# A change to a kernel

A Trainium2 kernel in raw Bass. Each change is traced through the code before it is run; then its result is given, and at the end why.

## The inputs

From the reference program:

~~~python
D_MODEL = 2048
BATCH = 1
SEQ = 256
DEPTH = 2
N_MEM = 256
HEAD_DIM = 128
MEM_HEADS = 4
MEM_WIDTH = MEM_HEADS * HEAD_DIM
LRU_WIDTH = D_MODEL - MEM_WIDTH
LRU_BLOCKS = LRU_WIDTH // HEAD_DIM
CONV_WIDTH = 4
LRU_C = 8.0
DIL_GROUPS = ((128, 1), (512, 4), (2048, 16))
DIL_WIDTH = D_MODEL - MEM_WIDTH
DIL_HEADS = DIL_WIDTH // HEAD_DIM
HEADS_PER_GROUP = DIL_HEADS // len(DIL_GROUPS)
D_FF = -(-8 * D_MODEL // (3 * 256)) * 256
Q_BLOCK = 128
N_A = DEPTH // 2
N_B = DEPTH - N_A
RMS_EPS = 1e-6
NEG_INF = -1e30
kernel_name = "yoco_rglru_dilated_swa_hybrid"
_drawn_inputs = setup_inputs
def setup_inputs(seed: int = 0) -> dict:
    key = jax.random.key(seed)
    keys = iter(jax.random.split(key, 64))
    f32 = jnp.float32
    D = D_MODEL
    def nrm(shape, scale):
        return jax.random.normal(next(keys), shape, f32) * scale
    def gain(shape):
        return 1.0 + nrm(shape, 0.05)
    a0 = jax.random.uniform(next(keys), (N_A, LRU_WIDTH), f32, 0.9, 0.999)
    sig_l = a0 ** (1.0 / LRU_C)
    lam = jnp.log(sig_l) - jnp.log1p(-sig_l)
    return {
        "x": nrm((BATCH, SEQ, D), 1.0),
        "mem": nrm((BATCH, N_MEM, D), 1.0),
        "mem_norm_g": gain((D,)),
        "a_pre_mix_g": gain((N_A, D)),
        "a_post_mix_g": gain((N_A, D)),
        "a_pre_ffn_g": gain((N_A, D)),
        "a_post_ffn_g": gain((N_A, D)),
        "a_w_in": nrm((N_A, D, 2 * LRU_WIDTH + MEM_WIDTH), D ** -0.5),
        "a_conv_w": nrm((N_A, CONV_WIDTH, LRU_WIDTH), CONV_WIDTH ** -0.5),
        "a_conv_b": nrm((N_A, LRU_WIDTH), 0.02),
        "a_gate_a_w": nrm((N_A, LRU_BLOCKS, HEAD_DIM, HEAD_DIM), HEAD_DIM ** -0.5),
        "a_gate_a_b": nrm((N_A, LRU_WIDTH), 0.1),
        "a_gate_x_w": nrm((N_A, LRU_BLOCKS, HEAD_DIM, HEAD_DIM), HEAD_DIM ** -0.5),
        "a_gate_x_b": nrm((N_A, LRU_WIDTH), 0.1),
        "a_lambda": lam,
        "a_w_mem_kv": nrm((N_A, D, 2 * MEM_WIDTH), D ** -0.5),
        "a_w_out": nrm((N_A, LRU_WIDTH + MEM_WIDTH, D), (LRU_WIDTH + MEM_WIDTH) ** -0.5),
        "a_w_ffn_in": nrm((N_A, D, 2 * D_FF), D ** -0.5),
        "a_w_ffn_out": nrm((N_A, D_FF, D), D_FF ** -0.5),
        "kv_norm_g": gain((D,)),
        "w_kv_shared": nrm((D, 2 * DIL_WIDTH), D ** -0.5),
        "b_pre_mix_g": gain((N_B, D)),
        "b_post_mix_g": gain((N_B, D)),
        "b_pre_ffn_g": gain((N_B, D)),
        "b_post_ffn_g": gain((N_B, D)),
        "b_w_in": nrm((N_B, D, DIL_WIDTH + MEM_WIDTH), D ** -0.5),
        "b_w_mem_kv": nrm((N_B, D, 2 * MEM_WIDTH), D ** -0.5),
        "b_w_out": nrm((N_B, DIL_WIDTH + MEM_WIDTH, D), (DIL_WIDTH + MEM_WIDTH) ** -0.5),
        "b_w_ffn_in": nrm((N_B, D, 2 * D_FF), D ** -0.5),
        "b_w_ffn_out": nrm((N_B, D_FF, D), D_FF ** -0.5),
    }
def setup_inputs(seed=0):
    import zlib
    import numpy as np
    out = dict(_drawn_inputs(seed))
    spreads = {}
    factors = {'mem_norm_g': 3.181, 'a_gate_a_b': 2.701, 'a_gate_x_b': 3.347, 'kv_norm_g': 7.348}
    for name, (base, spread) in spreads.items():
        noise = np.random.default_rng([zlib.crc32(name.encode()), seed]).standard_normal(out[name].shape)
        drawn = base * np.exp(spread * noise) if base else spread * noise
        out[name] = __import__('jax').numpy.asarray(drawn.astype(out[name].dtype))
    for name, factor in factors.items():
        out[name] = (out[name] * factor).astype(out[name].dtype)
    return out
~~~

## The kernel

This version passes the check below. Parts that the changes do not touch are left out, as marked.

~~~python
from contextlib import ExitStack
import concourse.bass as bass
import numpy as np
from concourse import mybir
F32 = mybir.dt.float32
F32R = mybir.dt.float32r
ALU = mybir.AluOpType
ACT = mybir.ActivationFunctionType
AX = mybir.AxisListType
P = 128
D = 2048
SEQ = 256
N_MEM = 256
TT = SEQ // P
KT = D // P
# ... lines 16 to 19 left out
D_FF = 5632
FKT = D_FF // P
COLS = 512
FT = COLS // P
UK = 2
UNIT = UK * COLS
RING = 4
CU = KT // UK
FCU = FKT // UK
EPS = 1e-6
SCALE = float(P) ** -0.5
# ... lines 31 to 35 left out
ORDER_A = [12, 13, 14, 15] + list(range(12))
# ... lines 37 to 45 left out
UNIT0, CHUNK0 = {}, {}
# ... lines 47 to 52 left out
class Sems:
    def __init__(self, sem):
# ... lines 55 to 58 left out
        self.post_g_in = sem("post_g_in")
        self.out_stored = sem("out_stored")
# ... lines 61 to 68 stand in the diff
        self.rstd_ready = sem("rstd_ready")
        self.diag_ready = sem("diag_ready")
        self.spread_done = sem("spread_done")
        self.spread_ready = sem("spread_ready")
        self.h_new = sem("h_new")
        self.hn_ready = sem("hn_ready")
        self.tp_ready = sem("tp_ready")
        self.xhi_ready = sem("xhi_ready")
        self.xT_ready = sem("xT_ready")
# ... lines 78 to 118 left out
def units_by(c):
    for name, chunks, units in STAGES:
# ... lines 121 to 128 stand in the diff
        def sb(name, shape, dt=F32):
            return ctx.enter_context(nc.sbuf_tensor(name, shape, dt))
        S = Sems(lambda name: ctx.enter_context(nc.semaphore(name)))
        landed = [ctx.enter_context(nc.semaphore(f"landed{s}")) for s in range(RING)]
# ... lines 133 to 136 left out
        piece = sb("piece", [P, 2, TT * COLS])
        kv_B = sb("kv_B", [P, 2, HEADS_M * N_MEM])
        ident = sb("identity", [P, P])
# ... lines 140 to 142 left out
        gain = sb("gain", [P, 6, KT])
# ... lines 144 to 147 left out
        x_at = (nc.sbuf_base + 31) // 32 * 32
        sb("area", [P, (x_size + m_size) // 4])
        m_at = x_at + x_size
        def at(name, shape, offset, dt=F32):
            return nc.alloc_sbuf_tensor_at(name, shape, dt, offset=offset)
# ... lines 153 to 159 stand in the diff
        d_lo = at("d_lo", [P, HEADS_D, SEQ], x_at + 12288, F32R)
        mix_hi = at("mix_hi", [P, KT, SEQ], m_at, F32R)
        mix_lo = at("mix_lo", [P, KT, SEQ], m_at + half, F32R)
# ... lines 163 to 172 left out
        v_D = at("v_D", [P, TT, HEADS_D * P], o + 12288)
        q_D = at("q_D", [P, HEADS_D, SEQ], o + 24576)
        far = at("far", [P, GROUPS, 2 * P], o + 36864)
# ... lines 176 to 182 stand in the diff
            "p (a b) -> p a b", a=2)
        kv_flat = kv_B[:].rearrange("p a b -> p (a b)")
        small = piece[:].rearrange("p a b -> p (a b)")
# ... lines 186 to 190 left out
        gemm_ps = [ctx.enter_context(nc.psum_tensor(f"gemm_ps{i}", [P, 1024], F32)) for i in range(2)]
        side_ps = [ctx.enter_context(nc.psum_tensor(f"side_ps{i}", [P, 1024], F32)) for i in range(2)]
# ... lines 193 to 200 stand in the diff
            return st[:, 2 * n:2 * n + 2]
        def rstd(n):
            return st[:, 10 + 2 * n:12 + 2 * n]
        def y_ssq(layer_stage):
            return st[:, 32:40]
        def y_rstd():
            return st[:, 40:42]
        mx, nmx, zz, rz = st[:, 44:46], st[:, 46:48], st[:, 48:50], st[:, 50:52]
        tiny, one, scrap1 = st[:, 60:61], st[:, 61:62], st[:, 62:63]
        mem_in = [ctx.enter_context(nc.semaphore(f"mem_in{q}")) for q in range(4)]
# ... lines 211 to 216 left out
        def dil_pt_ps(g):
            return (side_ps[1][:, 512:896], side_ps[0][:, 0:384], side_ps[1][:, 0:384])[g]
        def dil_o_ps(g):
# ... lines 220 to 229 stand in the diff
                    sp.dma_start(raw[:, s, :], stream[bass.ds(i * RING + s, 1)].rearrange("a p n -> (a p) n")
# ... lines 231 to 237 stand in the diff
        def _(pool):
# ... lines 239 to 244 stand in the diff
                pool.dma_start(token_buffers(name)[1][:], post_g[n:n + 1, :].to_broadcast([P, D])
                               ).then_inc(S.post_g_in, 16)
                if name == "ffn_outA":
                    pool.wait_ge(S.unit_used, UNIT0["qmB"])
# ... lines 249 to 260 stand in the diff
                            end = last and k == UK - 1 and part == 2
                            if feature:
                                mm = pe.matmul(acc[:, t * SEQ:(t + 1) * SEQ], w_part[:, slot, w], a_part,
                                               start=begin and t % 2 == 0, stop=end, skip_group_check=True)
# ... lines 265 to 313 stand in the diff
                    pe.wait_ge(S.ones_set, 1)
                k = (0, None, 1, 2, 3)[n]
                pe.wait_ge(S.diag_ready, k + 1)
                for t in range(TT):
                    mm = pe.matmul(side_ps[0][:, t * P:(t + 1) * P], ones[:], diag[:, t, :], start=True, stop=True)
                mm.then_inc(S.spread_done, 1)
            def mem_head(layer, head, step):
# ... lines 321 to 323 left out
                if step == 0:
# ... lines 325 to 330 left out
                    for t in range(TT):
                        mm = pe.matmul(ps[:, t * N_MEM:(t + 1) * N_MEM], q[:, head, t * P:(t + 1) * P],
# ... lines 333 to 383 left out
            def dil_values(i):
# ... lines 385 to 388 left out
                for g in range(GROUPS):
# ... lines 390 to 392 left out
                    for k in range(2):
                        mm = pe.matmul(dil_o_ps(g)[:, P:SEQ], v_D[:, k, v], pt[:, (1 + k) * P:(2 + k) * P],
                                       start=k == 0, stop=k == 1)
                    mm.then_inc(S.dil_o, 1)
            def pair_of(c):
                return c % 2
# ... lines 399 to 401 left out
            x_acts, m_acts, mid_acts = tiles_of(xT_hi, xT_lo), tiles_of(mix_hi, mix_lo), tiles_of(mid_hi, mid_lo)
# ... lines 403 to 406 left out
            for c in range(4):
                def after(u, c=c):
# ... lines 409 to 416 stand in the diff
            pe.wait_ge(S.xT_ready, TURN0[2])
            chunk(u0, c0, u0, pair_of(c0), True, x_acts, k_all)
            for c in range(len(XG)):
                def after(u, c=c):
                    n = CU * c + u
# ... lines 422 to 430 stand in the diff
            def wait_mix_A(u):
                if u == 0:
                    pe.wait_ge(S.m_ready, HEADS_M)
                elif u % 2 == 0:
# ... lines 435 to 441 stand in the diff
                chunk(u0, c0, u0, pair_of(c0), True, x_acts, k_all, before=turns(norm))
                spread_rstd(norm)
# ... lines 444 to 448 left out
                u0, c0 = UNIT0[name], CHUNK0[name]
# ... lines 450 to 452 left out
                        pe.wait_ge(S.mid_lo_done, first_pair + u // 2 + 1)
# ... lines 454 to 460 stand in the diff
            spread_rstd(3)
            pe.wait_ge(S.xT_ready, TURN0[4])
            for c in range(9):
                def after(u, c=c):
# ... lines 465 to 473 left out
                u0, c0 = UNIT0["kB"] + CU * c, CHUNK0["kB"] + c
# ... lines 475 to 480 left out
            def last_trios(u):
                n = 9 * CU + u
                if n in DIL_O:
                    dil_values(DIL_O.index(n))
# ... lines 485 to 491 stand in the diff
            def split(n, slot, first_use=False):
                act.wait_ge(landed[slot], n_landed(n, slot))
                if not first_use:
                    act.wait_ge(S.unit_used, n + (1 - RING))
                act.activation(w_hi[:, slot, :], raw[:, slot, :], ACT.Copy).then_inc(S.hi_done, 1)
# ... lines 497 to 500 left out
            def split_range(n0, count):
                turns = count // RING if count > 2 * RING else 0
                if turns:
                    with act.Fori(0, turns) as i:
                        for u in range(RING):
                            split(i * RING + (n0 + u), (n0 + u) % RING)
                for n in range(n0 + turns * RING, n0 + count):
                    split(n, n % RING, n < RING)
            def norm_squares(n):
                src, _ = norm_plan(n)
                for t in range(TT):
                    if n + t:
                        act.wait_ge(S.sq_summed, TT * n + t)
                    if n == 0:
                        for q in range(4):
                            act.wait_ge(mem_in[q], 16)
# ... lines 517 to 523 stand in the diff
                                   ).then_inc(S.sq_summed, 1)
# ... lines 525 to 529 left out
            def x_rows(q):
# ... lines 531 to 560 stand in the diff
                act.wait_ge(S.unit_used, units_by(c + 1))
                act.activation(dst, gemm_ps[c % 2][:], ACT.Copy).then_inc(S.chunk_drained, 1)
            def drain_values(c, dst, n):
                act.wait_ge(S.unit_used, units_by(c + 1))
                for t in range(TT):
# ... lines 566 to 581 stand in the diff
                for t in range(TT):
                    ins = act.activation(piece[:, 0, t * N_MEM:(t + 1) * N_MEM],
                                         side_ps[0][:, t * N_MEM:(t + 1) * N_MEM], ACT.Exp,
                                         bias=nmx[:, t:t + 1], scale=SCALE, accum_out=zz[:, t:t + 1])
                ins.then_inc(S.att_exp, 1)
# ... lines 587 to 608 left out
            def decays(j):
# ... lines 610 to 614 left out
                for b in range(FT):
                    k = FT * j + b
                    act.activation(bb[:, b, :], rr[:, b, :], ACT.Tanh, scale=lc[:, 1, k:k + 1])
                    ins = act.activation(aa[:, b, :], rr[:, b, :], ACT.Exp, scale=lc[:, 0, k:k + 1])
# ... lines 619 to 625 left out
            def copy_xb(j, c):
# ... lines 627 to 629 left out
                act.activation(xbp[:, :, TAPS - 1:], gemm_ps[c % 2][:].rearrange("p (a b) -> p a b", a=FT), ACT.Copy
                               ).then_inc(S.chunk_drained, 1)
            def gelu(j, c):
                act.wait_ge(S.unit_used, units_by(c + 1))
                if j:
                    act.wait_ge(S.y_ready, j)
                act.activation(flat(ge[:]), gemm_ps[c % 2][:], ACT.Gelu_apprx_tanh).then_inc(S.chunk_drained, 1)
            act.dma_start(ident[:], ident_in).then_inc(S.consts_in, 16)
# ... lines 638 to 644 stand in the diff
            for n in range(CU, UNIT0["xg"]):
                split_range(n, 1)
                if n == 11:
                    copy_spread(0)
                    act.wait_ge(S.lru_abs, 1)
                    act.activation(lc[:, 2, :], lc[:, 2, :], ACT.Exp, scale=-1.0).then_inc(S.lru_ez, 1)
                if n == 12:
                    norm_squares(1)
                if n == 13:
# ... lines 654 to 661 stand in the diff
                    drain_values(3, v_B, 0)
            for n in range(7 * CU):
                split_range(UNIT0["xg"] + n, 1)
                if n == 3:
                    drain(CHUNK0["qmA"], flat(q_A[:]))
                if n % 2 == 0 and 6 <= n <= 28:
                    mem_react(0, n // 2 - 3)
                for c, (branch, j) in enumerate(XG):
                    if branch == "x" and n == LRU_AT[j]:
                        copy_xb(j, CHUNK0["xg"] + c)
# ... lines 672 to 684 stand in the diff
            def token_stage(name, units):
# ... lines 686 to 697 stand in the diff
                act.wait_ge(S.hid_ready, k)
                act.activation(flat(mid_hi[:, at_tile, :]), piece[:, 1, :], ACT.Copy).then_inc(S.mid_hi_done, 1)
            def ffn_in(layer):
                name = "ffn_in" + layer
                u0 = UNIT0[name]
# ... lines 703 to 736 left out
            for n in range(10 * CU):
# ... lines 738 to 747 left out
                if n - 4 in DIL_PT:
                    i = DIL_PT.index(n - 4)
                    for g in range(GROUPS):
                        act.wait_ge(S.dil_pt, GROUPS * i + g + 1)
                        act.activation(dPT[i][:, g * 384:(g + 1) * 384], dil_pt_ps(g), ACT.Copy).then_inc(S.dil_ptc, 1)
                if n - 4 in DIL_O:
                    i = DIL_O.index(n - 4)
                    for g in range(GROUPS):
                        act.wait_ge(S.dil_o, GROUPS * i + g + 1)
                        act.activation(d_hi[:, GROUPS * i + g, :], dil_o_ps(g), ACT.Copy).then_inc(S.d_hi, 1)
            token_stage("outB", CU)
            post_norm("outB", 6, 4, UNIT0["ffn_inB"])
# ... lines 760 to 766 stand in the diff
            steps = [0]
            def step(ins):
                steps[0] += 1
                ins.then_inc(S.dve_step, 1)
                dve.wait_ge(S.dve_step, steps[0])
            def split(n, slot):
                dve.wait_ge(S.hi_done, n + 1)
                dve.tensor_tensor(w_lo[:, slot, :], raw[:, slot, :], w_hi[:, slot, :].bitcast(F32), ALU.subtract
                                  ).then_inc(S.lo_done, 1)
            def split_range(n0, count):
                turns = count // RING if count > 2 * RING else 0
                if turns:
                    with dve.Fori(0, turns) as i:
                        for u in range(RING):
                            split(i * RING + (n0 + u), (n0 + u) % RING)
                for n in range(n0 + turns * RING, n0 + count):
                    split(n, n % RING)
            def lo_part(dst, whole, hi):
                return dve.tensor_tensor(dst, whole, hi, ALU.subtract)
            def variance(src):
                dve.tensor_scalar(st[:, 54:56], src, 1.0 / D, EPS, ALU.mult, ALU.add).then_inc(S.var_ready, 1)
            def norm_var(n):
                dve.wait_ge(S.sq_summed, TT * (n + 1))
# ... lines 790 to 793 left out
            def rstd_diag(n):
# ... lines 795 to 822 stand in the diff
                rstd_diag(n)
            def drain(c, dst):
                k = 1 if c < CHUNK0["qmA"] else 3
                dve.wait_ge(S.spread_ready, k)
                dve.wait_ge(S.unit_used, units_by(c + 1))
# ... lines 828 to 854 stand in the diff
                if stp == 0:
# ... lines 856 to 858 left out
                    dve.tensor_scalar(nmx, mx, -SCALE, None, ALU.mult).then_inc(S.att_mx, 1)
                    dve.wait_ge(S.att_exp, n + 1)
                    step(dve.reciprocal(rz, zz))
                    for t in range(TT):
                        p = piece[:, 0, t * N_MEM:(t + 1) * N_MEM]
                        ins = dve.tensor_scalar(p, p, rz[:, t:t + 1], None, ALU.mult)
# ... lines 865 to 908 left out
            def decay_constants():
# ... lines 910 to 922 left out
                step(dve.scalar_tensor_tensor(t, acc, 2.0, t, ALU.mult, ALU.add))
                step(dve.tensor_scalar(lc[:, 0, :], t, -LRU_C, None, ALU.mult))
# ... lines 925 to 931 stand in the diff
            lam = lr[:, 7, :]
            step(dve.tensor_scalar(lc[:, 7, :], lam, -1.0, None, ALU.mult))
            dve.tensor_tensor(lc[:, 2, :], lc[:, 7, :], lam, ALU.max).then_inc(S.lru_abs, 1)
            for n in range(CU, UNIT0["xg"]):
# ... lines 936 to 938 left out
                if n == 12:
# ... lines 940 to 947 stand in the diff
                    decay_constants()
            for n in range(7 * CU):
                split_range(UNIT0["xg"] + n, 1)
                if n % 2 == 0 and 6 <= n <= 28:
                    mem_react(0, n // 2 - 3)
# ... lines 953 to 963 stand in the diff
            def token_stage(name, units):
# ... lines 965 to 977 stand in the diff
                k0 = 11 * "AB".index(layer)
                def scaled(to, c, u):
                    dve.wait_ge(S.unit_used, u)
                    dve.tensor_tensor(piece[:, to, :].rearrange("p (a b) -> p a b", a=FT),
                                      gemm_ps[(c0 + to) % 2][:].rearrange("p (a b) -> p a b", a=FT),
                                      spread[:].unsqueeze(1).to_broadcast([P, FT, SEQ]), ALU.mult
                                      ).then_inc(S.chunk_drained, 1)
# ... lines 985 to 1044 left out
            for n in range(10 * CU):
# ... lines 1046 to 1050 left out
                for c in range(3):
                    if n == CU * (1 + c) + 3:
                        drain(CHUNK0["kB"] + c, kT_D[:, FT * c:FT * c + FT, :])
                    if n == CU * (4 + c) + 3:
                        drain(CHUNK0["qB"] + c, q_D[:, FT * c:FT * c + FT, :])
# ... lines 1056 to 1062 left out
                                ).then_inc(S.d_ready, 1)
            token_stage("outB", CU)
# ... lines 1065 to 1074 stand in the diff
        block = w[:, c:c + COLS].reshape(-1, P, COLS)[k_order]
        block = block.reshape(-1, UK, P, COLS).transpose(0, 2, 1, 3)
# ... lines 1077 to 1082 left out
def kernel(**inputs):
# ... lines 1084 to 1087 left out
    units = []
# ... lines 1089 to 1122 left out
~~~

## The check

Each version is built for the chip and then run in the instruction-level simulator with its race detector on. The run must end, and the outputs must be finite and agree with the reference within bounds. A version can fail by a data race, a semaphore race, a deadlock, NaN or inf, wrong values, a read of memory that it has not written, or a refusal by the build. The simulator fills memory that was never written with NaN and refuses most reads of bytes that still belong to an earlier tile. The race detector takes semaphore waits and drains, with what follows from them, as order. Queue order serves between TensorE's matmuls and transposes, except in the row-tile case below; on another engine it does not order a compute instruction's write after an earlier compute instruction's read, whatever the distance. It also counts as data races, when nothing orders them, two engines on one PSUM bank and 32-partition quadrant, reads included; two matmuls from different row tiles of one tiling mode into one bank and quadrant; and two Pool instructions in which different Q7 cores both read or both write the same 16 partitions, the cores being counted from each operand's start partition. A wait on an engine's compute instruction covers its earlier compute instructions. Most reads of SBUF or PSUM bytes last written under another tensor's name are refused, padding included.

## Change 1, to the kernel above

~~~diff
--- before.py
+++ after.py
@@ -61,8 +61,9 @@
         self.hi_done = sem("hi_done")
         self.lo_done = sem("lo_done")
         self.unit_used = sem("unit_used")
+        self.tile0_done = sem("tile0_done")
         self.chunk_drained = sem("chunk_drained")
-        self.y_scaled = sem("y_scaled")
+        self.y_squared = sem("y_squared")
         self.sq_summed = sem("sq_summed")
         self.var_ready = sem("var_ready")
         self.std_ready = sem("std_ready")
@@ -121,8 +122,9 @@
         if c <= CHUNK0[name] + chunks:
             return UNIT0[name] + units * (c - CHUNK0[name])
 NORM_GAINS = (1, 1, 1, 2, 1)
-GROUP0 = [4 * n for n in range(5)]
-TURN0 = [4 * sum(NORM_GAINS[:n]) for n in range(5)]
+GROUPS_N = KT // UK
+GROUP0 = [GROUPS_N * n for n in range(5)]
+TURN0 = [GROUPS_N * sum(NORM_GAINS[:n]) for n in range(5)]
 TOKEN_STAGES = ("outA", "ffn_outA", "outB", "ffn_outB")
 def build(nc, stream, x, mem, gains, lru, gate_w, post_g, dist, ident_in, out):
     with ExitStack() as ctx:
@@ -153,7 +155,8 @@
         half = KT * SEQ * 4
         xT_hi = at("xT_hi", [P, KT, SEQ], x_at, F32R)
         xT_lo = at("xT_lo", [P, KT, SEQ], x_at + half, F32R)
-        yg = at("yg", [P, 4, TT, COLS], x_at)
+        mem_rows = at("mem_rows", [P, 4, TT, COLS], x_at)
+        yg = at("yg", [P, GROUPS_N, TT, UK * P], x_at)
         pg = at("pg", [P, D], x_at + 16384)
         scrap = at("scrap", [P, D], x_at + 24576)
         d_hi = at("d_hi", [P, HEADS_D, SEQ], x_at, F32R)
@@ -176,7 +179,7 @@
         m_hi_B = at("m_hi_B", [P, HEADS_M, SEQ], o + 43008, F32R)
         m_lo_B = at("m_lo_B", [P, HEADS_M, SEQ], o + 47104, F32R)
         q_B = at("q_B", [P, HEADS_M, SEQ], o + 51200)
-        yg_B = at("yg_B", [P, 4, TT, COLS], m_at)
+        yg_B = at("yg_B", [P, GROUPS_N, TT, UK * P], m_at)
         pg_B = at("pg_B", [P, D], m_at + 16384)
         scrap_B = at("scrap_B", [P, D], m_at + 24576)
         kT_B, v_B = kv_B[:, 0, :].rearrange("p (a b) -> p a b", a=HEADS_M), kv_B[:, 1, :].rearrange(
@@ -193,8 +196,10 @@
         block = ctx.enter_context(nc.Block())
         def norm_plan(n):
             to_x, to_m = (xT_hi, xT_lo), (mix_hi, mix_lo)
-            return ((yg, ((0, *to_m),)), (h, ((1, *to_x),)), (h, ((2, *to_x),)),
+            return ((mem_rows, ((0, *to_m),)), (h, ((1, *to_x),)), (h, ((2, *to_x),)),
                     (h, ((4, *to_x), (3, *to_m))), (h, ((5, *to_x),)))[n]
+        def turned_ps(g):
+            return side_ps[g // 2 % 2][:, g % 2 * COLS:(g % 2 + 1) * COLS]
         def token_buffers(name):
             return (yg_B, pg_B, scrap_B) if name == "outB" else (yg, pg, scrap)
         def ssq(n):
@@ -220,10 +225,20 @@
             return (side_ps[0][:, 768:1024], side_ps[0][:, 0:256], side_ps[1][:, 0:256])[g]
         @block.sync
         def _(sp):
-            for s in range(RING):
-                cols = slice(s * COLS, (s + 1) * COLS)
-                sp.dma_start(yg[:, s, :, :], mem[:, cols].rearrange("(t p) n -> p t n", p=P)).then_inc(mem_in[s], 16)
+            def load_mem(q):
+                cols = slice(q * COLS, (q + 1) * COLS)
+                sp.dma_start(mem_rows[:, q, :, :], mem[:, cols].rearrange("(t p) n -> p t n", p=P)
+                             ).then_inc(mem_in[q], 16)
+            def load_unit(s):
                 sp.dma_start(raw[:, s, :], stream[s]).then_inc(landed[s], 16)
+            load_mem(0)
+            load_unit(0)
+            load_mem(1)
+            load_unit(1)
+            load_unit(2)
+            load_mem(2)
+            load_unit(3)
+            load_mem(3)
             with sp.Fori(1, N_UNITS // RING) as i:
                 for s in range(RING):
                     sp.wait_ge(S.lo_done, i * RING + (s + 1 - RING))
@@ -231,7 +246,7 @@
                                  ).then_inc(landed[s], 16)
             for q in range(4):
                 cols = slice(q * COLS, (q + 1) * COLS)
-                sp.wait_ge(S.h_new, 3 * 4 * TT + TT * (q + 1))
+                sp.wait_ge(S.h_new, 3 * GROUPS_N * TT + TT * (q + 1))
                 sp.dma_start(out[:, cols].rearrange("(t p) n -> p t n", p=P), h[:, :, cols]).then_inc(S.out_stored, 16)
             sp.wait_ge(S.out_stored, 16 * 4)
         @block.gpsimd
@@ -239,6 +254,7 @@
             pool.memset(ones[:], 1.0).then_inc(S.ones_set, 1)
             pool.dma_start(flat(lr[:]), lru).then_inc(S.lru_in, 16)
             pool.memset(xbp[:, :, 0:TAPS - 1], 0.0).then_inc(S.pads_zero, 1)
+            pool.wait_ge(S.unit_used, CU)
             pool.dma_start(flat(gw[:]), gate_w).then_inc(S.gates_in, 16)
             for n, name in enumerate(TOKEN_STAGES):
                 pool.wait_ge(S.unit_used, UNIT0[name])
@@ -249,12 +265,12 @@
                     pool.dma_start(flat(far[:]), dist).then_inc(S.far_in, 16)
         @block.tensor
         def _(pe):
-            def unit(n, slot, feature, acts, kts, first, last, pair):
+            def unit(n, slot, feature, acts, kts, first, last, pair, tiles):
                 acc = gemm_ps[pair]
                 pe.wait_ge(S.lo_done, n + 1)
                 for k, kt in enumerate(kts):
                     a_hi, a_lo = acts(kt)
-                    for t in range(FT if feature else TT):
+                    for t in tiles:
                         w = slice(k * COLS + (t * P if feature else 0), k * COLS + (t * P + P if feature else COLS))
                         for part, (w_part, a_part) in enumerate(((w_hi, a_hi), (w_hi, a_lo), (w_lo, a_hi))):
                             begin = first and k == 0 and part == 0
@@ -265,49 +281,57 @@
                             else:
                                 mm = pe.matmul(acc[:, t * COLS:(t + 1) * COLS], a_part[:, t * P:(t + 1) * P],
                                                w_part[:, slot, w], start=begin, stop=end)
-                mm.then_inc(S.unit_used, 1)
-            def chunk(n, c, base, pair, feature, acts, kts, before=None, after=None):
+                return mm
+            def chunk(n, c, base, pair, feature, acts, kts, before=None, after=None, tile0_first=False):
                 if not isinstance(c, int) or c >= 2:
                     pe.wait_ge(S.chunk_drained, c - 1)
                 units = len(kts) // UK
-                for u in range(units):
+                def products(u, tiles):
+                    return unit(n + u, (base + u) % RING, feature, acts, kts[UK * u:UK * u + UK], u == 0,
+                                u == units - 1, pair, tiles)
+                for u in range(units - 2 if tile0_first else units):
                     if before:
                         before(u)
-                    unit(n + u, (base + u) % RING, feature, acts, kts[UK * u:UK * u + UK], u == 0,
-                         u == units - 1, pair)
+                    products(u, range(FT if feature else TT)).then_inc(S.unit_used, 1)
                     if after:
                         after(u)
-            def turn_group(n, q):
+                if tile0_first:
+                    if before:
+                        before(units - 2)
+                        before(units - 1)
+                    products(units - 2, [0])
+                    products(units - 1, [0]).then_inc(S.tile0_done, 1)
+                    products(units - 2, [1]).then_inc(S.unit_used, 1)
+                    products(units - 1, [1]).then_inc(S.unit_used, 1)
+            def turn_group(n, g):
                 src, _ = norm_plan(n)
                 if n == 0:
-                    if q == 0:
+                    if g == 0:
                         pe.wait_ge(S.consts_in, 32)
-                    pe.wait_ge(mem_in[q], 16)
+                    pe.wait_ge(mem_in[g // 2], 16)
                 elif n == 1:
-                    pe.wait_ge(S.hn_ready, q + 1)
-                    if q == 0:
+                    pe.wait_ge(S.hn_ready, g // 2 + 1)
+                    if g == 0:
                         pe.wait_ge(S.spread_ready, 1)
                 else:
-                    pe.wait_ge(S.h_new, 4 * TT * (n - 2) + TT * (q + 1))
-                if GROUP0[n] + q >= 2:
-                    m, qq = (n, q - 2) if q >= 2 else (n - 1, q + 2)
-                    pe.wait_ge(S.xT_ready, TURN0[m] + NORM_GAINS[m] * (qq + 1))
-                for k in range(4):
+                    pe.wait_ge(S.h_new, TT * (GROUPS_N * (n - 2) + g + 1))
+                if GROUP0[n] + g >= 4:
+                    m, gg = (n, g - 4) if g >= 4 else (n - 1, g + 4)
+                    pe.wait_ge(S.xT_ready, TURN0[m] + NORM_GAINS[m] * (gg + 1))
+                for k in range(UK):
                     for t in range(TT):
-                        rows = (piece[:, q % 2, t * COLS + k * P:t * COLS + (k + 1) * P] if n == 1 else
-                                src[:, q, t, k * P:(k + 1) * P] if n == 0 else
-                                src[:, t, (4 * q + k) * P:(4 * q + k + 1) * P])
-                        tr = pe.transpose(side_ps[q % 2][:, k * SEQ + t * P:k * SEQ + (t + 1) * P], rows, ident[:])
+                        col = (UK * (g % 2) + k) * P
+                        rows = (piece[:, g // 2 % 2, t * COLS + col:t * COLS + col + P] if n == 1 else
+                                src[:, g // 2, t, col:col + P] if n == 0 else
+                                src[:, t, (UK * g + k) * P:(UK * g + k + 1) * P])
+                        tr = pe.transpose(turned_ps(g)[:, k * SEQ + t * P:k * SEQ + (t + 1) * P], rows, ident[:])
                 tr.then_inc(S.tp_ready, 1)
             def turns(n):
+                ahead = 2 if n else 1
                 def before(u):
-                    if u == 0:
-                        turn_group(n, 0)
-                        turn_group(n, 1)
-                    if u in (2, 4):
-                        turn_group(n, u // 2 + 1)
-                    if u % 2 == 0:
-                        pe.wait_ge(S.xT_ready, TURN0[n] + NORM_GAINS[n] * (u // 2) + 1)
+                    for g in range(0 if u == 0 else u + ahead, min(u + ahead + 1, GROUPS_N)):
+                        turn_group(n, g)
+                    pe.wait_ge(S.xT_ready, TURN0[n] + NORM_GAINS[n] * u + 1)
                 return before
             def spread_rstd(n):
                 if n == 0:
@@ -409,8 +433,8 @@
                     n = CU * c + u
                     if n == CU - 1:
                         spread_rstd(0)
-                    if n in (14, 16, 18, 20):
-                        turn_group(1, (n - 14) // 2)
+                    if 14 <= n < 14 + GROUPS_N:
+                        turn_group(1, n - 14)
                 chunk(CU * c, c, CU * c, pair_of(c), c % 2 == 0, m_acts, k_all, before=turns(0) if c == 0 else None,
                       after=after)
             u0, c0 = UNIT0["qmA"], CHUNK0["qmA"]
@@ -422,9 +446,9 @@
                     if n % 2 == 0 and 2 <= n <= 24:
                         mem_head(0, (n // 2 - 1) // 3, (n // 2 - 1) % 3)
                     for j, at_unit in enumerate(LRU_AT):
-                        if n == at_unit + 1:
+                        if n == at_unit + 2:
                             gates(j, 0)
-                        if n == at_unit + 3:
+                        if n == at_unit + 4:
                             gates(j, 1)
                 u0, c0 = UNIT0["xg"] + CU * c, CHUNK0["xg"] + c
                 chunk(u0, c0, u0, pair_of(c0), True, x_acts, k_all, after=after)
@@ -435,7 +459,8 @@
                     pe.wait_ge(S.y_ready, u // 2)
             for c in range(4):
                 u0, c0 = UNIT0["outA"] + CU * c, CHUNK0["outA"] + c
-                chunk(u0, c0, u0, pair_of(c0), False, m_acts, ORDER_A, before=wait_mix_A if c == 0 else None)
+                chunk(u0, c0, u0, pair_of(c0), False, m_acts, ORDER_A, before=wait_mix_A if c == 0 else None,
+                      tile0_first=True)
             def ffn(layer, norm):
                 name = "ffn_in" + layer
                 u0, c0 = UNIT0[name], CHUNK0[name]
@@ -454,7 +479,7 @@
                 with pe.Fori(0, 2) as i:
                     for c in range(2):
                         chunk(i * (2 * FCU) + (u0 + FCU * c), i * 2 + (c0 + c), u0 + FCU * c, pair_of(c0 + c), False,
-                              mid_acts, list(range(FKT)), before=wait_mid if c == 0 else None)
+                              mid_acts, list(range(FKT)), before=wait_mid if c == 0 else None, tile0_first=True)
             ffn("A", 2)
             u0, c0 = UNIT0["qmB"], CHUNK0["qmB"]
             chunk(u0, c0, u0, pair_of(c0), True, x_acts, k_all, before=turns(3))
@@ -485,7 +510,7 @@
             for c in range(4):
                 u0, c0 = UNIT0["outB"] + CU * c, CHUNK0["outB"] + c
                 chunk(u0, c0, u0, pair_of(c0), False, mix_B, ORDER_B, before=wait_mix_B if c == 0 else None,
-                      after=last_trios if c == 0 else None)
+                      after=last_trios if c == 0 else None, tile0_first=True)
             ffn("B", 4)
         @block.scalar
         def _(act):
@@ -517,7 +542,7 @@
                     elif n == 1:
                         act.wait_ge(S.x_in, 16)
                     else:
-                        act.wait_ge(S.h_new, 4 * TT * (n - 1))
+                        act.wait_ge(S.h_new, GROUPS_N * TT * (n - 1))
                     scraps, rows = ((small.rearrange("p (a b) -> p a b", a=4), src[:, :, t, :]) if n == 0 else
                                     (small, src[:, t, :]))
                     act.activation(scraps, rows, ACT.Square, accum_out=ssq(n)[:, t:t + 1]
@@ -531,30 +556,31 @@
                 if q == 0:
                     act.wait_ge(S.rstd_ready, 1)
                 if q >= 2:
-                    act.wait_ge(S.tp_ready, GROUP0[1] + q - 1)
+                    act.wait_ge(S.tp_ready, GROUP0[1] + 2 * (q - 1))
                 for t in range(TT):
                     ins = act.activation(piece[:, q % 2, t * COLS:(t + 1) * COLS], h[:, t, q * COLS:(q + 1) * COLS],
                                          ACT.Copy, scale=rstd(1)[:, t:t + 1])
                 ins.then_inc(S.hn_ready, 1)
-            def turned_hi(n, q):
+            def turned_hi(n, g):
                 _, targets = norm_plan(n)
-                act.wait_ge(S.tp_ready, GROUP0[n] + q + 1)
+                act.wait_ge(S.tp_ready, GROUP0[n] + g + 1)
                 for row, hi_to, _ in targets:
-                    for k in range(4):
-                        ins = act.activation(hi_to[:, 4 * q + k, :], side_ps[q % 2][:, k * SEQ:(k + 1) * SEQ], ACT.Copy,
-                                             scale=gain[:, row, 4 * q + k:4 * q + k + 1])
+                    for k in range(UK):
+                        kt = UK * g + k
+                        ins = act.activation(hi_to[:, kt, :], turned_ps(g)[:, k * SEQ:(k + 1) * SEQ], ACT.Copy,
+                                             scale=gain[:, row, kt:kt + 1])
                 ins.then_inc(S.xhi_ready, 1)
             def copy_spread(k):
                 act.wait_ge(S.spread_done, k + 1)
                 act.activation(spread[:], side_ps[0][:, 0:SEQ], ACT.Copy).then_inc(S.spread_ready, 1)
             def turned_chunk(n, k, u0):
-                turned_hi(n, 0)
-                turned_hi(n, 1)
-                split_range(u0 + 4, 1)
-                turned_hi(n, 2)
-                split_range(u0 + 5, 2)
-                turned_hi(n, 3)
-                split_range(u0 + 7, 1)
+                for g in range(GROUPS_N):
+                    if n == 0:
+                        split(g, g % RING, g < RING)
+                    turned_hi(n, g)
+                    if n and g in (0, 2, 3, 4, 5):
+                        u = u0 + (g + 2 if g else 3)
+                        split(u, u % RING)
                 norm_squares(n)
                 norm_std(k)
             def drain(c, dst):
@@ -566,16 +592,17 @@
                     ins = act.activation(dst[:, t, :], gemm_ps[c % 2][:, t * COLS:(t + 1) * COLS], ACT.Copy,
                                          scale=rstd(n)[:, t:t + 1])
                 ins.then_inc(S.chunk_drained, 1)
-            def y_squares(name, c):
+            def y_squares(name, c, t):
                 s = TOKEN_STAGES.index(name)
-                act.wait_ge(S.sq_summed, (s + 2) * TT)
-                act.wait_ge(S.chunk_drained, CHUNK0[name] + c)
-                for t in range(TT):
-                    act.wait_ge(S.y_scaled, TT * (4 * s + c) + t + 1)
-                    ins = act.activation(token_buffers(name)[2][:, t * COLS:(t + 1) * COLS],
-                                         gemm_ps[(CHUNK0[name] + c) % 2][:, t * COLS:(t + 1) * COLS],
-                                         ACT.Square, accum_out=y_ssq(name)[:, 2 * c + t:2 * c + t + 1])
-                ins.then_inc(S.chunk_drained, 1)
+                if t == 0:
+                    act.wait_ge(S.tile0_done, 4 * s + c + 1)
+                    if s + c:
+                        act.wait_ge(S.y_squared, TT * (4 * s + c))
+                else:
+                    act.wait_ge(S.unit_used, units_by(CHUNK0[name] + c + 1))
+                act.activation(token_buffers(name)[2][:, t * COLS:(t + 1) * COLS],
+                               gemm_ps[(CHUNK0[name] + c) % 2][:, t * COLS:(t + 1) * COLS], ACT.Square,
+                               accum_out=y_ssq(name)[:, 2 * c + t:2 * c + t + 1]).then_inc(S.y_squared, 1)
             def mem_softmax(layer, head):
                 n = HEADS_M * layer + head
                 act.wait_ge(S.att_mx, n + 1)
@@ -638,7 +665,6 @@
             act.dma_start(flat(gain[:]), gains).then_inc(S.consts_in, 16)
             act.wait_ge(S.one_set, 1)
             load_sqrt()
-            split_range(0, 4)
             act.wait_ge(S.consts_in, 32)
             turned_chunk(0, 0, 0)
             act.dma_start(h[:], x.rearrange("(t p) n -> p t n", p=P)).then_inc(S.x_in, 16)
@@ -654,8 +680,8 @@
                     norm_std(1)
                 if n in (14, 16, 18, 20):
                     x_rows((n - 14) // 2)
-                if n in (18, 20, 22, 24):
-                    turned_hi(1, (n - 18) // 2)
+                if 18 <= n < 18 + GROUPS_N:
+                    turned_hi(1, n - 18)
                 if n == 19:
                     drain_values(1, v_A, 0)
                 if n == 35:
@@ -672,13 +698,12 @@
                     if branch == "g" and n == CU * (c + 1) + 3:
                         gelu(j, CHUNK0["xg"] + c)
                 for j, at_unit in enumerate(LRU_AT):
-                    if n == at_unit + 5:
+                    if n == at_unit + 6:
                         gate_sigmoids(j, 0)
-                    if n == at_unit + 7:
+                    if n == at_unit + 8:
                         gate_sigmoids(j, 1)
-                    if n == at_unit + 8:
                         decays(j)
-                    if n == at_unit + 10:
+                    if n == at_unit + 11:
                         root(j)
                     if n == Y_AT[j]:
                         y_hi_part(j)
@@ -686,12 +711,15 @@
                 for c in range(1, 4):
                     n0 = UNIT0[name] + units * c
                     split_range(n0, 4)
-                    y_squares(name, c - 1)
+                    for t in range(TT):
+                        y_squares(name, c - 1, t)
                     split_range(n0 + 4, units - 4)
             def post_norm(name, k, norm, next_unit):
-                split_range(next_unit, 4)
                 load_sqrt()
-                y_squares(name, 3)
+                split_range(next_unit, 2)
+                y_squares(name, 3, 0)
+                split(next_unit + 2, (next_unit + 2) % RING)
+                y_squares(name, 3, 1)
                 norm_std(k)
                 turned_chunk(norm, k + 1, next_unit)
             def mid_hi_part(k, at_tile):
@@ -760,7 +788,8 @@
             ffn_in("B")
             token_stage("ffn_outB", FCU)
             load_sqrt()
-            y_squares("ffn_outB", 3)
+            for t in range(TT):
+                y_squares("ffn_outB", 3, t)
             norm_std(8)
         @block.vector
         def _(dve):
@@ -795,28 +824,31 @@
                 for t in range(TT):
                     ins = dve.tensor_scalar(diag[:, t, :], ident[:], rstd(n)[:, t:t + 1], None, ALU.mult)
                 ins.then_inc(S.diag_ready, 1)
-            def turned_lo(n, q):
+            def turned_lo(n, g):
                 _, targets = norm_plan(n)
-                dve.wait_ge(S.xhi_ready, GROUP0[n] + q + 1)
+                dve.wait_ge(S.xhi_ready, GROUP0[n] + g + 1)
                 for row, hi_to, lo_to in targets:
-                    for k in range(4):
-                        ins = dve.scalar_tensor_tensor(lo_to[:, 4 * q + k, :], side_ps[q % 2][:, k * SEQ:(k + 1) * SEQ],
-                                                       gain[:, row, 4 * q + k:4 * q + k + 1],
-                                                       hi_to[:, 4 * q + k, :].bitcast(F32), ALU.mult, ALU.subtract)
+                    for k in range(UK):
+                        kt = UK * g + k
+                        ins = dve.scalar_tensor_tensor(lo_to[:, kt, :], turned_ps(g)[:, k * SEQ:(k + 1) * SEQ],
+                                                       gain[:, row, kt:kt + 1], hi_to[:, kt, :].bitcast(F32), ALU.mult,
+                                                       ALU.subtract)
                     ins.then_inc(S.xT_ready, 1)
-            def turned_chunk(n, k, u0, h_rows=None):
-                h_rows = h_rows or (lambda q: None)
-                h_rows(0)
-                h_rows(1)
-                turned_lo(n, 0)
-                h_rows(2)
-                turned_lo(n, 1)
-                h_rows(3)
-                split_range(u0 + 4, 1)
-                turned_lo(n, 2)
-                split_range(u0 + 5, 2)
-                turned_lo(n, 3)
-                split_range(u0 + 7, 1)
+            def turned_chunk(n, k, u0, name=None):
+                for g in range(3 if n else 0):
+                    residual(name, g)
+                for g in range(GROUPS_N):
+                    if n == 0:
+                        split(g, g % RING)
+                    turned_lo(n, g)
+                    if n and g == 0:
+                        y_scale(name, 3, 1)
+                        dve.wait_ge(S.chunk_drained, CHUNK0[name] + 4)
+                    if n and g in (0, 2, 3, 4, 5):
+                        u = u0 + (g + 2 if g else 3)
+                        split(u, u % RING)
+                    if n and g + 3 < GROUPS_N:
+                        residual(name, g + 3)
                 norm_var(n)
                 dve.wait_ge(S.std_ready, k + 1)
                 step(dve.reciprocal(rstd(n), st[:, 56:58]))
@@ -828,27 +860,34 @@
                 dve.tensor_tensor(dst, gemm_ps[c % 2][:].rearrange("p (a b) -> p a b", a=FT),
                                   spread[:].unsqueeze(1).to_broadcast([P, FT, SEQ]), ALU.mult
                                   ).then_inc(S.chunk_drained, 1)
-            def y_scale(name, c):
+            def y_scale(name, c, t):
                 s = TOKEN_STAGES.index(name)
-                cc = CHUNK0[name] + c
                 y_to, g, _ = token_buffers(name)
-                dve.wait_ge(S.unit_used, units_by(cc + 1))
                 dve.wait_ge(S.post_g_in, 16 * (s + 1))
-                cols = slice(c * COLS, (c + 1) * COLS)
-                for t in range(TT):
-                    dve.tensor_tensor(y_to[:, c, t, :], gemm_ps[cc % 2][:, t * COLS:(t + 1) * COLS], g[:, cols],
-                                      ALU.mult).then_inc(S.y_scaled, 1)
+                dve.wait_ge(S.y_squared, TT * (4 * s + c) + t + 1)
+                ins = dve.tensor_tensor(
+                    y_to[:, 2 * c:2 * c + 2, t, :],
+                    gemm_ps[(CHUNK0[name] + c) % 2][:, t * COLS:(t + 1) * COLS].rearrange("p (a b) -> p a b", a=2),
+                    g[:, c * COLS:(c + 1) * COLS].rearrange("p (a b) -> p a b", a=2), ALU.mult)
+                if t == TT - 1:
+                    ins.then_inc(S.chunk_drained, 1)
             def y_norm(name, k):
-                dve.wait_ge(S.chunk_drained, CHUNK0[name] + 4)
+                s = TOKEN_STAGES.index(name)
+                dve.wait_ge(S.y_squared, TT * 4 * (s + 1))
                 step(dve.tensor_reduce(st[:, 42:44], y_ssq(name).rearrange("p (c t) -> p t c", t=TT), AX.X, ALU.add))
                 variance(st[:, 42:44])
+                dve.wait_ge(S.chunk_drained, CHUNK0[name] + 3)
                 dve.wait_ge(S.std_ready, k + 1)
                 step(dve.reciprocal(y_rstd(), st[:, 56:58]))
-            def residual(name, q):
-                cols = slice(q * COLS, (q + 1) * COLS)
+            def residual(name, g, groups=1):
+                cols = slice(g * UK * P, (g + groups) * UK * P)
                 for t in range(TT):
-                    dve.scalar_tensor_tensor(h[:, t, cols], token_buffers(name)[0][:, q, t, :], y_rstd()[:, t:t + 1],
-                                             h[:, t, cols], ALU.mult, ALU.add).then_inc(S.h_new, 1)
+                    a, b = token_buffers(name)[0][:, g:g + groups, t, :], h[:, t, cols]
+                    if groups == 1:
+                        a = a.rearrange("p a b -> p (a b)")
+                    else:
+                        b = b.rearrange("p (a b) -> p a b", a=groups)
+                    dve.scalar_tensor_tensor(b, a, y_rstd()[:, t:t + 1], b, ALU.mult, ALU.add).then_inc(S.h_new, 1)
             def mem_react(layer, slot):
                 head, stp = slot // 3, slot % 3
                 n = HEADS_M * layer + head
@@ -925,7 +964,6 @@
                 dve.tensor_scalar(lc[:, 1, :], t, LRU_C, None, ALU.mult).then_inc(S.lru_c, 1)
             dve.memset(one, 1.0)
             dve.memset(tiny, 1e-30).then_inc(S.one_set, 1)
-            split_range(0, 4)
             dve.wait_ge(S.consts_in, 32)
             turned_chunk(0, 0, 0)
             dve.wait_ge(S.lru_in, 16)
@@ -940,8 +978,8 @@
                     norm_var(1)
                 if n == 13:
                     norm_rstd(1, 1)
-                if n in (18, 20, 22, 24):
-                    turned_lo(1, (n - 18) // 2)
+                if 18 <= n < 18 + GROUPS_N:
+                    turned_lo(1, n - 18)
                 if n == 27:
                     drain(2, kT_B)
                 if n == 30:
@@ -953,11 +991,11 @@
                 for j, at_unit in enumerate(LRU_AT):
                     if at_unit <= n < at_unit + TAPS:
                         conv(j, TAPS - 1 - (n - at_unit))
-                    if n == at_unit + 8:
+                    if n == at_unit + 9:
                         lru_input(j)
-                    if n == at_unit + 9:
+                    if n == at_unit + 10:
                         lru_ratio(j)
-                    if n == at_unit + 11:
+                    if n == at_unit + 12:
                         lru_scan(j)
                     if n == Y_AT[j]:
                         lru_out(j)
@@ -965,13 +1003,15 @@
                 for c in range(1, 4):
                     n0 = UNIT0[name] + units * c
                     split_range(n0, 4)
-                    y_scale(name, c - 1)
+                    for t in range(TT):
+                        y_scale(name, c - 1, t)
                     split_range(n0 + 4, units - 4)
             def post_norm(name, k, norm, next_unit):
-                split_range(next_unit, 4)
-                y_scale(name, 3)
+                split_range(next_unit, 2)
+                y_scale(name, 3, 0)
+                split(next_unit + 2, (next_unit + 2) % RING)
                 y_norm(name, k)
-                turned_chunk(norm, k + 1, next_unit, lambda q: residual(name, q))
+                turned_chunk(norm, k + 1, next_unit, name)
             def ffn_in(layer):
                 name = "ffn_in" + layer
                 u0, c0 = UNIT0[name], CHUNK0[name]
@@ -1065,10 +1105,14 @@
             post_norm("outB", 6, 4, UNIT0["ffn_inB"])
             ffn_in("B")
             token_stage("ffn_outB", FCU)
-            y_scale("ffn_outB", 3)
+            y_scale("ffn_outB", 3, 0)
             y_norm("ffn_outB", 8)
             for q in range(4):
-                residual("ffn_outB", q)
+                if q == 1:
+                    y_scale("ffn_outB", 3, 1)
+                if q == 3:
+                    dve.wait_ge(S.chunk_drained, CHUNK0["ffn_outB"] + 4)
+                residual("ffn_outB", 2 * q, 2)
 def tiles(w, k_order, cols):
     out = []
     for c in cols:
~~~

### Trace

1. The diff, in order.
   - Semaphores: `tile0_done` is added and `y_scaled` becomes `y_squared`.
   - `GROUPS_N` = 8; `GROUP0` and `TURN0` are rescaled.
   - `mem_rows` is split from `yg`; `yg` and `yg_B` become [P,8,2,256].
   - `turned_ps(g)` gives one bank per group: `side_ps[g//2%2]`, half `g%2`.
   - The first loads are interleaved. The `out` store waits on a rescaled `h_new`. The `gw` load waits for `unit_used` 8.
   - PE: `tiles` and `tile0_first` are added; `turn_group` and `turns` work per two k-tiles; the gates move one unit later.
   - ACT and DVE: splits are interleaved with turns; squares come before scaling, per tile; `chunk_drained` for token stages moves from ACT to DVE; LRU slots shift by one or nothing; the `sq_summed` wait leaves `y_squares`.

2. Sizes. `yg` is 8*2*256*4 = 16384 B and `mem_rows` is 4*2*512*4 = 16384 B. Both end where `pg` starts, at x_at+16384. `pg` is 8192 B and `scrap` fills the rest to 32768. The PE reads `src[:, g // 2, t, col:col + P]` and ACT reads `src[:, :, t, :]`, both under the name `mem_rows`. Every `yg` group is written by `y_scale` before `residual` reads it. Names agree.

3. Norm 0. Can the interleaving lock? `ahead` is 1, so `before(0)` turns groups 0 and 1, `before(3)` group 4, `before(6)` group 7, and `before(7)` has an empty range. Group 4 waits for `xT_ready` 1, which is group 0 in the same bank. ACT at g=4 runs `split(4, 0, False)`, which waits `unit_used` 1. Unit 0 needs `lo_done` 1, `xT_ready` 1 and group 1 turned, all produced at g=0 or by the PE and DMA. At g=7 the split waits `unit_used` 4; unit 3 needs `xT_ready` 4. The chain advances.

4. Norm 1. `turn_group(1, g)` follows unit 14+g. `x_rows(2)` overwrites piece half 0 after `tp_ready` 8+2, when groups 0 and 1 have been read. Group 4, after unit 18, waits `hn_ready` 3 and `xT_ready` TURN0[1]+1. Both come from loop trip 18, whose split waits only `unit_used` 15. Group 7 is turned after unit 21 and copied at trip 25, before qmA's wait for `TURN0[2]` = 16. Group 0 also waits `spread_ready` 1 and `xT_ready` 5, covering side bank 0.

5. `tile0_first`. For 8 units, units 0 to 5 run whole, then (6,[0]), (7,[0]) with `tile0_done`, (6,[1]), (7,[1]) with `unit_used` each. Holding two slots needs unit 7 split, which waits only for unit 4 used. `start` belongs to u==0 and `stop` to u==7, per tile; each tile has its own 512-column bank. ACT squares bank 0 while the PE writes bank 1, so there is no bank clash. In the `Fori` each of four trips posts one `tile0_done`; stage s, chunk c waits 4s+c+1.

6. `after` is not called for the last two units. Could `last_trios` lose work? ACT handles `n - 4 in DIL_O` for n below 80, so it handles entries up to 75, hence u at most 3 in this chunk. Units 0 to 5 still call it. `wait_mix_A(6)` and `wait_mid` still run before their products.

7. Squares, scaling and drains. `y_scale` waits `y_squared` 2*(4s+c)+t+1, so DVE reads a bank only after ACT has finished it, and on t=1 posts `chunk_drained`. Were the two engines' increments of that semaphore left unordered? Through `y_squared` the DVE increment follows all earlier ACT drains; a later ACT drain follows PE work that waited on later DVE `xT_ready`. Scrap rewrite for the next chunk waits `y_squared` of the previous one. The removed `sq_summed` wait covered norm squares, which write `piece`, not `scrap`; at s=0 `tile0_done` already follows PE reads of `xT_lo`. `y_ssq` is rewritten only after the PE consumed `xT_ready` posted behind the old `tensor_reduce`.

8. Dropping `unit_used` from `y_scale(…, 0)` lets `yg` be written while tile 1 still reads activations. In earlier chunks `yg` was already written while the following chunk read the same activations, so for their parts of `yg` the regions had to be disjoint; chunk 3's part, which the earlier version wrote only after the whole chunk, is likely disjoint too.

9. Post norm. ACT splits next and next+1, waiting `unit_used` up to next-2, reachable before the held pair; then tile 0, then the split waiting next-1, then tile 1. DVE follows the same order and `y_norm` waits `y_squared` 8(s+1). Residuals 0, 1, 2 read chunks 0 and 1, covered by `chunk_drained` CHUNK0+3. Deferred `y_scale(name, 3, 1)` runs after `turned_lo(n, 0)`.

10. Does that first turn destroy something still needed? `xT_lo` group 0 is x_at+16384 to 18432, gains columns 0 to 511 of `pg`. The deferred scale reads columns 1536 to 2047, which is group 3's place, and `dve.wait_ge(S.chunk_drained, CHUNK0[name] + 4)` precedes `turned_lo(3)`. `xT_hi` group g lies exactly on `yg` group g, both 2048 B, and ACT writes it after `h_new` for that group. Groups 6 and 7, filled late, are read by residuals issued at g=3 and 4, after the wait. Scrap falls under groups 4 to 7, after all squares.

11. Lock test of this chunk. PE `before(0)` needs three residuals, which come first. The g=2 split of u0+4 waits `unit_used` u0+1, met by unit 0. Group 3 needs residual 3 (after g=0), group 4 residual 4 and `xT_ready` of group 0, group 7 residual 7 (after g=4). Split u0+7 at g=5 waits unit 3, needing lo u0+4 and turn 3, both done. No circle. For norm 3, `TURN0[3] + 2*u + 1` counts the `to_x` row first.

12. Final stage: `residual(…, 2q, 2)` posts two `h_new` per q; the store waits 48+2(q+1). q=3 reads groups 6 and 7 after the CHUNK0+4 wait. Shapes on both sides are [P,2,256].

13. LRU shifts. Gates sit at +2 and +4, sigmoids +6 and +8, input +9, ratio +10, root +11, scan +12. The producer order is kept. `LRU_AT`, `Y_AT` and the semaphore waits inside those helpers are left out; if a `Y_AT` fell before the scan, `lru_out` would stall.

14. Weighing: no printed line fails. The riskiest new access is the late `y_scale(name, 3, 1)` reading `pg` beside `xT_lo` writes, closed by the byte ranges and the CHUNK0+4 wait. The unseen `Y_AT` leaves some doubt. The forecast is a pass.

Verdict before the run: it passes the check (chance of passing: 81 in 100).

### Result

The version passed the check.

## Why change 1 passed

A near version deadlocked:

~~~text
DeadlockException: Deadlock detected!
simulate(): machine quiescent with 49 timeline(s) still parked — deadlock:
  core 0 I-10728: parked on SemWait { wait: SyncWait { sync_type: semaphore, id: 122, ant_name: Some("xhi_ready"), wait_mode: sem_ge_imm, wait_value: Some(15), wait_reg: None }, receive_overhead_ns: 7 }
  core 0 I-12509: parked on SemWait { wait: SyncWait { sync_type: semaphore, id: 107, ant_name: Some("lo_done"), wait_mode: sem_ge_reg, wait_value: None, wait_reg: Some("SP_tmp_110") }, receive_overhead_ns: 0 }
[cut]
~~~

From that version to this one:

~~~diff
--- before.py
+++ after.py
@@ -283,5 +283,5 @@
                                                w_part[:, slot, w], start=begin, stop=end)
                 return mm
-            def chunk(n, c, base, pair, feature, acts, kts, before=None, after=None):
+            def chunk(n, c, base, pair, feature, acts, kts, before=None, after=None, tile0_first=False):
                 if not isinstance(c, int) or c >= 2:
                     pe.wait_ge(S.chunk_drained, c - 1)
@@ -290,5 +290,5 @@
                     return unit(n + u, (base + u) % RING, feature, acts, kts[UK * u:UK * u + UK], u == 0,
                                 u == units - 1, pair, tiles)
-                for u in range(units if feature else units - 2):
+                for u in range(units - 2 if tile0_first else units):
                     if before:
                         before(u)
@@ -296,5 +296,5 @@
                     if after:
                         after(u)
-                if not feature:
+                if tile0_first:
                     if before:
                         before(units - 2)
@@ -460,5 +460,6 @@
             for c in range(4):
                 u0, c0 = UNIT0["outA"] + CU * c, CHUNK0["outA"] + c
-                chunk(u0, c0, u0, pair_of(c0), False, m_acts, ORDER_A, before=wait_mix_A if c == 0 else None)
+                chunk(u0, c0, u0, pair_of(c0), False, m_acts, ORDER_A, before=wait_mix_A if c == 0 else None,
+                      tile0_first=True)
             def ffn(layer, norm):
                 name = "ffn_in" + layer
@@ -479,5 +480,5 @@
                     for c in range(2):
                         chunk(i * (2 * FCU) + (u0 + FCU * c), i * 2 + (c0 + c), u0 + FCU * c, pair_of(c0 + c), False,
-                              mid_acts, list(range(FKT)), before=wait_mid if c == 0 else None)
+                              mid_acts, list(range(FKT)), before=wait_mid if c == 0 else None, tile0_first=True)
             ffn("A", 2)
             u0, c0 = UNIT0["qmB"], CHUNK0["qmB"]
@@ -510,5 +511,5 @@
                 u0, c0 = UNIT0["outB"] + CU * c, CHUNK0["outB"] + c
                 chunk(u0, c0, u0, pair_of(c0), False, mix_B, ORDER_B, before=wait_mix_B if c == 0 else None,
-                      after=last_trios if c == 0 else None)
+                      after=last_trios if c == 0 else None, tile0_first=True)
             ffn("B", 4)
         @block.scalar
~~~

The easiest place to break was the memory loop, where `after` does real work. It calls `chunk(CU * c, c, CU * c, pair_of(c), c % 2 == 0, m_acts, k_all, ...)`, so chunks 1 and 3 have `feature` False, yet `if 14 <= n < 14 + GROUPS_N: turn_group(1, n - 14)` needs `after` on each of units 14 to 21.

The near version held back the last two units under `if not feature`. The held units call no `after`. Chunk 1 covers units 8 to 15, so units 14 and 15 dropped `turn_group(1, 0)` and `turn_group(1, 1)`. Only six of eight groups were turned, and `tp_ready` and `xhi_ready` stop at 8 + 6 = 14. DVE's `turned_lo(1, 6)` waits for 8 + 6 + 1 = 15, the value in the message. I-10728 is likely that wait, and SP's parked `lo_done` wait likely follows from the stuck DVE.

Here `range(units - 2 if tile0_first else units)` and the default `tile0_first=False` keep the memory chunks whole. Only outA, ffn_out and outB pass `tile0_first=True`; of these only outB has an `after`, and its `last_trios` work falls at u 3 or earlier by the ACT loop's bound. The rule comes from the code.

On a chip. No chip run of this version is shown, and a pass in the simulator leaves that open.

The trace in hindsight. Step 4 carries the pass with "`turn_group(1, g)` follows unit 14+g", which is true, but no step asks whether the non-feature memory chunks lose their last two `after` calls. Step 6 raises that question for `last_trios` alone.

Step 5, "each of four trips", is false: `pe.Fori(0, 2)` has two trips of two chunks, giving four `tile0_done`. Step 5, "waits only for unit 4 used", is false: split 7 waits `unit_used` 4, so units 0 to 3.

Step 8 infers disjoint regions from the earlier version, with the place of the mid tiles left out. Step 13 rests on the unseen `Y_AT`; the run settles both for the simulator.

To carry over. When a chunk loop holds back its last units, list every caller that passes an `after` callback and check which calls fall on those units. A flag such as `feature` may select callers that the change did not mean.
